# A change to a kernel

A Trainium2 kernel in raw Bass. Each change is traced through the code before it is run; then its result is given, and at the end why.

## The inputs

From the reference program:

~~~python
D_MODEL = 1024
BATCH = 1
SEQ = 1024
DEPTH = 1
DEC_BATCH = 8
DEC_SEQ = 1
PAST_LEN = 8192
PAGE_SIZE = 128
CHUNK = 128
A_WIDTH = D_MODEL
A_HEADS = 8
A_HEAD_DIM = A_WIDTH // A_HEADS
B_WIDTH = D_MODEL
B_GROUPS = 8
CONV_W = 3
FFN_HIDDEN = ((8 * D_MODEL // 3 + 255) // 256) * 256
EPS = 1e-6
IN_COLS = 2 * A_WIDTH + 3 * B_WIDTH + 2 * D_MODEL
SPLITS = (A_WIDTH, 2 * A_WIDTH, 2 * A_WIDTH + B_WIDTH, 2 * A_WIDTH + 2 * B_WIDTH,
          2 * A_WIDTH + 3 * B_WIDTH, 2 * A_WIDTH + 3 * B_WIDTH + D_MODEL)
kernel_name = "hybrid_sgu_shortconv_decoder_step"
_drawn_inputs = setup_inputs
def setup_inputs(seed: int = 0) -> dict:
    key = jax.random.key(seed)
    ks = jax.random.split(key, 24)
    f32 = jnp.float32
    nrm = lambda k, shape, s: (jax.random.normal(k, shape, f32) * s)
    gain = lambda k, shape: (1.0 + 0.05 * jax.random.normal(k, shape, f32))
    return {
        "x_prompt": nrm(ks[0], (BATCH, SEQ, D_MODEL), 1.0),
        "x_sample": nrm(ks[1], (DEC_BATCH, DEC_SEQ, D_MODEL), 1.0),
        "state_conv": nrm(ks[2], (DEPTH, DEC_BATCH, CONV_W - 1, B_WIDTH), 0.5),
        "mix_pre_g": gain(ks[3], (DEPTH, D_MODEL)),
        "mix_post_g": gain(ks[4], (DEPTH, D_MODEL)),
        "w_in": nrm(ks[5], (DEPTH, D_MODEL, IN_COLS), D_MODEL ** -0.5),
        "sgu_ln_g": gain(ks[6], (DEPTH, A_WIDTH)),
        "sgu_ln_b": nrm(ks[7], (DEPTH, A_WIDTH), 0.02),
        "w_s": nrm(ks[8], (DEPTH, A_HEADS, CHUNK, CHUNK), CHUNK ** -0.5),
        "b_s": 1.0 + nrm(ks[9], (DEPTH, A_HEADS, CHUNK), 0.1),
        "conv_w": nrm(ks[10], (DEPTH, CONV_W, B_WIDTH), CONV_W ** -0.5),
        "w_a_out": nrm(ks[11], (DEPTH, A_WIDTH, D_MODEL), A_WIDTH ** -0.5),
        "w_b_out": nrm(ks[12], (DEPTH, B_WIDTH, D_MODEL), B_WIDTH ** -0.5),
        "w_o": nrm(ks[13], (DEPTH, D_MODEL, D_MODEL), D_MODEL ** -0.5),
        "ffn_pre_g": gain(ks[14], (DEPTH, D_MODEL)),
        "ffn_post_g": gain(ks[15], (DEPTH, D_MODEL)),
        "w_gate": nrm(ks[16], (DEPTH, D_MODEL, FFN_HIDDEN), D_MODEL ** -0.5),
        "w_up": nrm(ks[17], (DEPTH, D_MODEL, FFN_HIDDEN), D_MODEL ** -0.5),
        "w_down": nrm(ks[18], (DEPTH, FFN_HIDDEN, D_MODEL), FFN_HIDDEN ** -0.5),
    }
def setup_inputs(seed=0):
    import zlib
    import numpy as np
    out = dict(_drawn_inputs(seed))
    spreads = {}
    factors = {'sgu_ln_b': 2.875}
    for name, (base, spread) in spreads.items():
        noise = np.random.default_rng([zlib.crc32(name.encode()), seed]).standard_normal(out[name].shape)
        drawn = base * np.exp(spread * noise) if base else spread * noise
        out[name] = __import__('jax').numpy.asarray(drawn.astype(out[name].dtype))
    for name, factor in factors.items():
        out[name] = (out[name] * factor).astype(out[name].dtype)
    return out
~~~

## The kernel

This version passes the check below. Parts that the changes do not touch are left out, as marked.

~~~python
from contextlib import ExitStack
import numpy as np
import concourse.bass as bass
from concourse import mybir
D = 1024
SEQ = 1024
NS = 8
KT = D // 128
FFN = 2816
EPS = 1e-6
SEED = float(0x5F3759DF - (1 << 22) - (1 << 30))
CS = 258
CP = 260
TOK = 4 * CS
MP = KT // 2
J = FFN // 256
COL_U, COL_V, COL_B, COL_C, COL_X, COL_RA, COL_RB = (i * D for i in range(7))
# ... lines 18 to 24 stand in the diff
LO_ORDER = [0, 2, 1, 3, 4, 5, 6]
# ... lines 26 to 39 stand in the diff
RUNS += [(B_F, only[0]), (B_UP0, only[0]), (B_F, only[1]), (B_UP0, only[1])]
RUNS += [(b, both) for b in range(B_F + 2, B_END - 1)]
RUNS += [(B_END - 1, only[0]), (B_END - 1, only[1])]
R_LAST = len(RUNS) - 2
BASE, FIRST_RUN, LAST_RUN, SIDX = [0], {}, {}, []
# ... lines 45 to 50 left out
PL_ACT, PL_DVE = [0], [0]
# ... lines 52 to 58 left out
STAGE = [RAW_SLOT[b] + 2 if b in RAW_SLOT else b % 2 for b in range(B_END)]
LOADS = [STAGE[:b + 1].count(STAGE[b]) for b in range(B_END)]
def done(run, i):
    return BASE[run] + i + 1
# ... lines 63 to 66 left out
    return done(run, max(i for i, n in enumerate(QORDER[b]) if n // 2 == pos // 2))
# ... lines 68 to 78 left out
def lo_at(b, pos):
    return HI_AT[b] + 1 + (pos if b in QORDER else LO_ORDER.index(pos))
def kps(b):
    n = max(b - B_D, 0) // MP
# ... lines 83 to 92 stand in the diff
HT_ORDER = (0, 2, 1, 3)
O_CHUNKS = [(1, 0), (0, 0), (1, 1), (0, 1)]
O_LOADS = [0, 2, 1, 3, 4, 5, 6, 7]
# ... lines 96 to 102 stand in the diff
def build(nc, x_prompt, x_sample, state_conv, mix_pre_g, mix_post_g, w_in, sgu_ln_g, sgu_ln_b, w_s,
          b_s, conv_w, w_a_out, w_b_out, w_o, ffn_pre_g, ffn_post_g, w_gate, w_up, w_down,
          y_prompt, y_sample, conv_prompt, conv_sample, v_sample):
    f32, f32r, i32 = mybir.dt.float32, mybir.dt.float32r, mybir.dt.int32
    ALU, ACT = mybir.AluOpType, mybir.ActivationFunctionType
    MUL, ADD, SUB = ALU.mult, ALU.add, ALU.subtract
# ... lines 109 to 114 stand in the diff
    ht_dram = nc.dram_tensor("ht_dram", [4, 3, 128, 2, MP, CS], f32, kind="Internal").ap()
    ctx = ExitStack()
    with ctx:
# ... lines 118 to 120 left out
        def at(name, offset, shape, dt=f32):
            return nc.alloc_sbuf_tensor_at(name, shape, dt, offset=offset)
# ... lines 123 to 126 left out
        tp_at = take(8 * 2 * 2 * MP * CP * 4)
# ... lines 128 to 130 left out
        q_at = take(4 * 2 * CS * 4)
        sa_at = take(2080)
        sb_at = take(4 * CS * 4)
# ... lines 134 to 143 stand in the diff
        hq = at("hq", g_at, [128, 4, 2, CS])
        ht = at("ht", g_at + 4 * 2 * CS * 4, [128, 4, 2, CS])
        h_first = at("h_first", g_at + 8 * 2 * CS * 4, [128, 4, 2, CS])
# ... lines 147 to 153 left out
        pre2_gain = at("pre2_gain", ring_at + 6 * 2048, [128, 8, 512])[:, 0::7]
# ... lines 155 to 157 left out
        s_b, s_c = s_bc[:, 0], s_bc[:, 1]
# ... lines 159 to 170 left out
        smp_o = at("smp_o", sa_at, [128, KT, 32 + NS], f32r)
# ... lines 172 to 186 left out
        ps = ctx.enter_context(nc.psum_tensor("ps", [128, 8, 512], f32))
        def reg(r, gs):
            return ps[:, 2 * r + gs.start:2 * r + gs.stop, 0:CS]
        def slot(s, part, gs=both, kp=slice(0, MP)):
# ... lines 191 to 196 stand in the diff
            return ps[:, b:b + 2, :].rearrange("p a (k c) -> p (a k) c", c=128)[:, :, 0:n]
# ... lines 198 to 201 left out
        def ring(t, b, pos, kp=MP):
            return t[:, places(b)[pos], 0:128 * kp].rearrange("p (k c) -> p k c", c=128)
        def home(t):
            tb = t // 2
            return tb % 2, tb // 2, 128 * (t % 2)
# ... lines 207 to 243 left out
        def w_ring(b, pos, kp=MP):
# ... lines 245 to 250 left out
        def raw_part(b, pos, kp=MP):
# ... lines 252 to 286 left out
        prod_done = sem("prod_done")
        s1_done, u1_done, u2_done, u3_done = sem("s1_done"), sem("u1_done"), sem("u2_done"), sem("u3_done")
        c11_done, c22_done, c12_done, c21_done = sem("c11_done"), sem("c22_done"), sem("c12_done"), sem("c21_done")
        pl_act, pl_dve = sem("pl_act"), sem("pl_dve")
        a_hi, a_lo = sem("a_hi"), sem("a_lo")
        a_gated = sem("a_gated")
        b_hi, b_lo = sem("b_hi"), sem("b_lo")
        tx_sum, tx_hi, tx_lo = sem("tx_sum"), sem("tx_hi"), sem("tx_lo")
        t_in = [sem(f"t_in{n}") for n in range(4)]
        total_in = [sem(f"total_in{t}") for t in range(4)]
# ... lines 297 to 299 left out
        b_ready = sem("b_ready")
# ... lines 301 to 303 left out
        gate_in, h_ready = [sem(f"gate_in{n}") for n in range(4)], sem("h_ready")
        h_hi, h_lo = sem("h_hi"), sem("h_lo")
        o_in = [sem(f"o_in{m}") for m in range(KT)]
        o_hi, o_lo = sem("o_hi"), sem("o_lo")
        o_full, o_sq, o_scaled, o_packed = sem("o_full"), sem("o_sq"), sem("o_scaled"), sem("o_packed")
        post_in, pre2_in = sem("post_in"), sem("pre2_in")
# ... lines 310 to 314 left out
        first_in, ht_ready, ht_saved = sem("first_in"), sem("ht_ready"), [sem(f"ht_saved{t}") for t in range(4)]
# ... lines 316 to 324 left out
        def _(pe):
# ... lines 326 to 331 left out
            def turn_norm(i):
                rows = rows_of(V_TILES[i])
                pe.wait_ge(x_scaled, i + 1)
# ... lines 335 to 341 stand in the diff
            def v_tile(i):
                t = V_TILES[i]
# ... lines 344 to 353 left out
            def xn_parts(t, k):
                if t == 8:
                    return smp_hi[:, k, :], smp_lo[:, k, :]
                b, gg, off = home(t)
# ... lines 358 to 362 left out
            def v_sample_tile():
                pe.wait_ge(xn_lo_done, 1)
                for low, k in V_STEPS:
                    x_h, x_l = xn_parts(8, k)
# ... lines 367 to 430 left out
            def half(r, i, pair, ready=None):
                b, gs = RUNS[r]
                n = QORDER[b][i]
                outs = [ps[:, 2 * pair + c, 0:CS] for c in range(gs.start, gs.stop)]
                for a in range(2):
                    pos = 2 * (n // 2) + a
                    pe.wait_ge(w_lo, lo_at(b, pos))
                    if ready:
                        pe.wait_ge(*ready(2 * a + n % 2))
                    w_h, w_l = w_ring(b, pos)
                    s = quarter_slot(b, 2 * a + n % 2)
                    for kp in range(kps(b)):
                        ins = three(outs, w_h[:, kp], w_l[:, kp],
                                    *([tp[:, s, part, c, kp, 0:CS] for c in range(gs.start, gs.stop)] for part in range(2)),
                                    a == 0 and kp == 0, a == 1 and kp == kps(b) - 1)
                ins.then_inc(prod_done, 1)
            def bank_free(r, pair):
                b = RUNS[r][0]
                if b in QORDER:
                    if b in BY_ACT:
                        pe.wait_ge(pl_act, PL_ACT[r] + PLAIN_BANK.index(pair) + 1)
                    else:
                        pe.wait_ge(pl_dve, PL_DVE[r] + PLAIN_BANK.index(pair) + 1)
                else:
                    pe.wait_ge({Z: u2_done, W: c22_done, Y: c12_done, X: c21_done}[pair], SIDX[r])
            def product(r, p):
                b, gs = RUNS[r]
                pe.wait_ge(w_lo, lo_at(b, p))
                if p == 4:
                    pe.wait_ge(s1_done, SIDX[r])
                elif p == 5:
                    pe.wait_ge(c11_done, SIDX[r])
                elif p == 6:
                    pe.wait_ge(u1_done, SIDX[r])
                elif RUNS[r - 1][0] != b:
                    bank_free(r - 1, PBANK[p])
                pair, s = PBANK[p], slots_of(b)[p]
                outs = [ps[:, 2 * pair + c, 0:CS] for c in range(gs.start, gs.stop)]
                w_h, w_l = w_ring(b, p)
                for kp in range(kps(b)):
                    ins = three(outs, w_h[:, kp], w_l[:, kp],
                                *([tp[:, s, part, n, kp, 0:CS] for n in range(gs.start, gs.stop)] for part in range(2)),
                                kp == 0, kp == kps(b) - 1)
                ins.then_inc(prod_done, 1)
# ... lines 475 to 513 left out
            for r in range(B_C, B_A):
                for p in range(7):
# ... lines 516 to 518 left out
                    if r == B_RA + 1 and p == 5:
                        pe.wait_ge(tail_ready, KT)
                        pe.wait_ge(c22_done, SIDX[r])
                        pe.transpose(ps[0:(2 + NS) * KT, 2 * W, 0:128], tail[:, :, :].rearrange("p j m -> p (j m)"), ident[:, :]) \
                            .then_inc(tail_turned, 1)
            for i in range(4):
                bank_free(B_A - 1, PLAIN_BANK[i])
                half(B_A, i, PLAIN_BANK[i], lambda q: (a_lo, (2, 1, 3, 4)[q]))
            for r in range(B_A + 1, B_B):
                for p in range(7):
# ... lines 529 to 544 stand in the diff
                        rows, w = ((32 + NS, w_h), (NS, w_l))[part]
                        for n in range(2):
                            ins = pe.matmul(ps[0:rows, O_BANK[i] + n, :], smp_o[:, k, 0:rows], w[n],
# ... lines 548 to 554 stand in the diff
                    ins.then_inc(o_full, 1)
            def turn_x1n(i):
# ... lines 557 to 560 left out
                for k in range(KT):
# ... lines 562 to 568 stand in the diff
                        bank_free(B_F - 1, pair)
                    o_part(i, j, k)
            for i in range(2, 9):
# ... lines 572 to 578 stand in the diff
                    pe.wait_ge(o_scaled, i - 2)
                for j, k in enumerate(O_LOADS):
# ... lines 581 to 661 left out
        def _(sp):
# ... lines 663 to 733 left out
            SPILL = (0, 3, 1, 2)
            for b in range(B_C + 1, B_RA):
                mp, kind = (b - B_C) // 3, (b - B_C) % 3
                if kind == 2:
                    for i, n in enumerate(SPILL):
# ... lines 739 to 755 stand in the diff
                for i, n in enumerate(SPILL):
# ... lines 757 to 766 left out
            for b in range(B_A, B_F):
                if b == B_A + 1:
                    sp.wait_ge(prod_done, BASE[B_A + 1])
# ... lines 770 to 772 left out
                if b == B_B - 1:
                    for i, n in enumerate((3, 0, 2)):
                        sp.wait_ge(prod_done, done(b, i))
                        ob_load(n)
                if b + 1 < B_F:
                    gate_load(b + 1)
# ... lines 779 to 786 stand in the diff
                if i >= 2:
# ... lines 788 to 793 left out
            def x1_save(i):
                t = O_TILES[i]
# ... lines 796 to 807 stand in the diff
                res_load(i + 2)
# ... lines 809 to 815 left out
            for i, n in enumerate(QORDER[B_UP0]):
                sp.wait_ge(pl_dve, PL_DVE[LAST_RUN[B_UP0]] + i + 1)
                sp.dma_start(hid_dram[n, 0, :, :, 0, :], q[:, n]).then_inc(hid_saved[n], 16)
            def spill_hidden(j, i):
                n = SPILL[i]
                sp.wait_ge(hid_ready, 4 * (j - 1) + i + 1)
                k = max(k for k in range(3) if K_FIRST[k] <= j)
                sp.dma_start(hid_dram[n, k, :, :, j - K_FIRST[k], :], hq[:, n]).then_inc(hid_saved[n], 16)
# ... lines 824 to 830 stand in the diff
                sp.wait_ge(prod_done, free)
                for gg in range(2):
                    sp.dma_start(slot_f(s, 1, both, slice(0, kp))[:, gg], src[:, gg, 0:kp, :]).then_inc(counted, 16)
            def t_load(n, i, free):
# ... lines 835 to 841 stand in the diff
                last = b + 1 in (B_D, B_D + MP, B_D + 2 * MP)
                if b + 2 < B_END and not last:
# ... lines 844 to 877 left out
            def x1_load(u):
                if u == SAMPLES:
                    dst, src = y_rows[u][0:NS, :], x1_dram[8, 0:NS, :]
# ... lines 881 to 916 left out
        def _(pool):
# ... lines 918 to 933 left out
            def rest(b, p):
                kp = kps(b)
# ... lines 936 to 942 left out
                pool.tensor_tensor(lo, src, hi.bitcast(f32), SUB).then_inc(w_lo, 1)
            def prepare(b):
                for p in range(4) if b in QORDER else LO_ORDER:
                    rest(b, p)
            for b in range(B_F):
                prepare(b)
            for i, m in enumerate(O_LOADS):
                pool.wait_ge(o_hi, i + 1)
                pool.tensor_tensor(w_o_lo[m], w_o_raw[m], w_o_hi[m].bitcast(f32), SUB).then_inc(o_lo, 1)
            pool.wait_ge(h_hi, 16)
# ... lines 953 to 962 stand in the diff
                if e not in FIRST_SQUARES:
# ... lines 964 to 969 left out
                    pool.tensor_tensor(total, total, ysq(n % 2)[:, gs], ADD).then_inc(y_added, 1)
# ... lines 971 to 995 left out
            for v in range(0, 18, 3):
# ... lines 997 to 1003 left out
                pool.tensor_tensor(y, y, y_tmp[v // 3 % 2][0:rows, :], ADD).then_inc(y_pool, 1)
# ... lines 1005 to 1010 left out
        def total_samples(n):
            return tp_f[SLOT_A[4 + n]][:, 1, :, :, 256:CS]
        def hi_tokens(s, gg):
# ... lines 1014 to 1027 stand in the diff
            act.activation(warm, eps, ACT.Gelu_apprx_tanh)
            def square(i):
                rows = rows_of(V_TILES[i])
# ... lines 1031 to 1035 left out
            def wv_split(k):
                act.wait_ge(wv_in[k], 16)
                act.activation(wv_hi_t[:, k, :], gv[:, k, :], ACT.Copy).then_inc(wv_hi, 1)
# ... lines 1039 to 1044 left out
            def hi(b, p):
                kp = kps(b)
# ... lines 1047 to 1062 left out
            def prepare(b, first=0, last=7):
                for p in range(first, min(last, 4 if b in QORDER else 7)):
                    hi(b, p)
            def s1(r):
                gs = RUNS[r][1]
                act.wait_ge(prod_done, done(r, 0))
                if SIDX[r] > 1:
                    act.wait_ge(c21_done, SIDX[r] - 1)
                act.activation(s_a[:, gs], reg(Z, gs), ACT.Copy).then_inc(s1_done, 1)
# ... lines 1072 to 1158 left out
            for r in range(B_RA, B_A):
                last = r == B_A - 1
# ... lines 1161 to 1192 left out
                else:
                    prepare(r + 1, 6)
# ... lines 1195 to 1201 stand in the diff
            prepare(B_A + 1, 3)
            for r in range(B_A + 1, B_B):
                s1(r)
# ... lines 1205 to 1209 left out
                else:
# ... lines 1211 to 1213 left out
                    prepare(r + 1, 1, 2)
# ... lines 1215 to 1245 stand in the diff
                return g[0:rows_of(O_TILES[i]), :, b, gg, off:off + 128]
            def o_sqrt(i, col, counted):
                rows = rows_of(O_TILES[i])
                act.wait_ge(counted, 2 * i + 1)
                act.activation(small[0:rows, 24 + col:25 + col], small[0:rows, col:col + 1], ACT.Sqrt,
                               bias=eps[0:rows], scale=1.0 / D).then_inc(counted, 1)
            def o_square(i):
# ... lines 1253 to 1259 stand in the diff
            def x1_square(i):
# ... lines 1261 to 1265 left out
            def x1n_keep(i):
# ... lines 1267 to 1274 left out
                else:
                    b, gg, off = home(t)
                    dst = g[:, :, b, gg, off:off + 128]
# ... lines 1278 to 1350 left out
            def silu(n, ready, r):
                act.wait_ge(ready, SIDX[r])
                act.activation(q[:, n], q[:, n], ACT.Silu).then_inc(silu_ready, 1)
# ... lines 1354 to 1360 stand in the diff
            def t_begin(n, r, nb):
                s1(r)
# ... lines 1363 to 1387 left out
            def sq_gain(e):
# ... lines 1389 to 1395 left out
                if e in FIRST_SQUARES:
                    dst = ysum(b)
                else:
                    dst = ysq(n % 2)
                    if n >= 2:
                        act.wait_ge(y_added, n - 1)
                act.activation(dst[:, gs], g[:, m, b, gs], ACT.Square).then_inc(y_sq, 1)
                if e != 18:
                    gain(e)
            def gain(e):
                m, b, gs = y_event(e)
                act.activation(g[:, m, b, gs], g[:, m, b, gs], ACT.Copy, scale=par[:, P_OUT + m:P_OUT + m + 1]).then_inc(y_gained, 1)
            def down_copy(r, i):
# ... lines 1409 to 1415 stand in the diff
                if mp == 0:
                    for i, s in enumerate((7, 1, 2, 3)):
# ... lines 1418 to 1474 left out
        def _(dve):
# ... lines 1476 to 1577 left out
            def sums(b, i):
                if b in QORDER:
                    return
                kp, p = kps(b), (1, 3, 4, 5)[i]
                dve.wait_ge(prod_done, freed(b, p))
                dve.wait_ge(stage_in[STAGE[b]], 16 * LOADS[b])
                a11, a12, a21, a22 = (quarter(STAGE[b], k_odd, m_odd)[:, 0:kp] for k_odd, m_odd in ((0, 0), (1, 0), (0, 1), (1, 1)))
                out = ring(ring_f, b, p, kp)
                if i == 0:
                    ins = dve.tensor_tensor(out, a21, a22, ADD)
                elif i == 1:
                    dve.wait_ge(s_sum, SUM_BASE[b] + 1)
                    ins = dve.tensor_tensor(out, ring(ring_f, b, 1, kp), a11, SUB)
                elif i == 2:
                    ins = dve.tensor_tensor(out, a11, a21, SUB)
                else:
                    dve.wait_ge(s_sum, SUM_BASE[b] + 2)
                    ins = dve.tensor_tensor(out, a12, ring(ring_f, b, 3, kp), SUB)
                ins.then_inc(s_sum, 1)
            def c11(r, dst):
                gs = RUNS[r][1]
                dve.wait_ge(prod_done, done(r, 2))
                dve.wait_ge(s1_done, SIDX[r])
                dve.tensor_tensor(dst, reg(Y, gs), s_a[:, gs], ADD).then_inc(c11_done, 1)
            def u1(r):
                gs = RUNS[r][1]
                dve.wait_ge(prod_done, done(r, 3))
                dve.wait_ge(c11_done, SIDX[r])
                dve.tensor_tensor(s_a[:, gs], reg(X, gs), s_a[:, gs], ADD).then_inc(u1_done, 1)
            def u3(r, dst):
                gs = RUNS[r][1]
                dve.wait_ge(u1_done, SIDX[r])
                dve.tensor_tensor(dst, reg(W, gs), s_a[:, gs], ADD).then_inc(u3_done, 1)
            def u2(r):
                gs = RUNS[r][1]
                dve.wait_ge(prod_done, done(r, 4))
                dve.wait_ge(u3_done, SIDX[r])
                dve.tensor_tensor(s_a[:, gs], reg(Z, gs), s_a[:, gs], ADD).then_inc(u2_done, 1)
            def c22(r, dst):
                gs = RUNS[r][1]
                dve.wait_ge(u2_done, SIDX[r])
                dve.tensor_tensor(dst, reg(W, gs), s_a[:, gs], ADD).then_inc(c22_done, 1)
            def c12(r, dst):
                gs = RUNS[r][1]
                dve.wait_ge(u3_done, SIDX[r])
                dve.wait_ge(prod_done, done(r, 5))
                dve.tensor_tensor(dst, reg(Y, gs), dst, ADD).then_inc(c12_done, 1)
            def c21(r, dst):
                gs = RUNS[r][1]
                dve.wait_ge(prod_done, done(r, 6))
                dve.tensor_tensor(dst, reg(X, gs), s_a[:, gs], ADD).then_inc(c21_done, 1)
# ... lines 1629 to 1769 left out
            def b_run(r, mp):
# ... lines 1771 to 1783 left out
                dve.wait_ge(b_ready, 4 * mp + 1)
                c22(r, s_b[:, :])
                sums(r + 1, 2)
                dve.wait_ge(c22_done, SIDX[r])
                dve.tensor_tensor(q[:, 3], s_b[:, :], q[:, 3], MUL).then_inc(b_ready, 1)
                c12(r, s_c[:, :])
# ... lines 1790 to 1799 stand in the diff
                x_run(B_C + 3 * mp + 1, mp)
# ... lines 1801 to 1824 left out
            for n, r in enumerate(range(B_RA, B_A)):
                last = r == B_A - 1
# ... lines 1827 to 1848 left out
            def a_plain(i):
                n = QORDER[B_A][i]
                dve.wait_ge(prod_done, done(B_A, i))
                dve.wait_ge(gate_in[n], 16)
                if i < 2:
                    dve.wait_ge(tx_sum, 7 + i)
                dve.tensor_tensor(g[:, n // 2, n % 2], reg(PLAIN_BANK[i], both), q[:, n], MUL).then_inc(pl_dve, 1)
            def a_gate(r, n, src, ready):
                mp = r - B_A
                dve.wait_ge(ready, SIDX[r])
                dve.wait_ge(gate_in[n], 16 * (mp + 1))
                dve.tensor_tensor(g[:, 2 * mp + n // 2, n % 2], src, q[:, n], MUL).then_inc(a_gated, 1)
# ... lines 1861 to 1867 stand in the diff
            at_rest(0)
# ... lines 1869 to 1880 left out
            for r in range(B_A + 1, B_B):
                last = r == B_B - 1
# ... lines 1883 to 1903 left out
                dve.wait_ge(a_gated, at_r + 2)
# ... lines 1905 to 1908 left out
                elif last:
                    b_rest(3)
# ... lines 1911 to 1932 stand in the diff
                y = small[0:rows, 21:22] if col < 9 else small[0:rows, 43 + i % 2:44 + i % 2]
                dve.wait_ge(ready, 2 * i + 1)
                dve.tensor_scalar(a, small[0:rows, col:col + 1], -0.5 / D, -0.5 * EPS, MUL, ADD)
                dve.wait_ge(ready, 2 * i + 2)
# ... lines 1937 to 1950 left out
            def x1_norm(i):
                rows = rows_of(O_TILES[i])
                dst, src = (t[0:rows, :].rearrange("p (n c) -> p n c", n=2) for t in (x1n_rows, res[i % 2]))
# ... lines 1954 to 1966 left out
            def o_fold(i):
                b, gg, off = home(O_TILES[7])
                low = g[0:NS, :, b, gg, off:off + 128]
                whole, part = (ps[p:p + NS, O_BANK[i]:O_BANK[i] + 2, :].rearrange("p a (k c) -> p (a k) c", c=128) for p in (0, 32))
# ... lines 1971 to 2027 left out
            def t_rest(n, s):
                ks = slice(0, kps(B_D + MP * n))
                dve.wait_ge(t_hi, 8 * n + T_HI.index(s) + 1)
                dve.tensor_tensor(slot(s, 1, both, ks), slot_f(s, 1, both, ks), slot_v(s, 0, both, ks), SUB).then_inc(t_lo, 1)
            def hidden_total(j, t, src):
# ... lines 2033 to 2041 stand in the diff
                r = FIRST_RUN[b]
# ... lines 2043 to 2059 left out
                def hidden(n, i, ready):
                    dve.wait_ge(silu_ready, 4 * (j - 1) + 1 + i)
                    dve.wait_ge(ready, SIDX[r + 1])
                    dve.tensor_tensor(hq[:, n], hq[:, n], q[:, n], MUL).then_inc(hid_ready, 1)
# ... lines 2064 to 2070 stand in the diff
                    dve.wait_ge(ft_hi, 4)
                    dve.wait_ge(f_hi, 8)
# ... lines 2073 to 2098 left out
            def down_add(r, i):
# ... lines 2100 to 2103 left out
                part = g[:, n // 2, n % 2]
# ... lines 2105 to 2158 left out
            def y_root_of(n):
                base, sq, inv_y, tmp = y_small(n)
# ... lines 2161 to 2166 left out
                dve.scalar_tensor_tensor(inv_y, tmp, 1.5, inv_y, ADD, MUL).then_inc(y_rooted, 1)
                dve.wait_ge(y_rooted, n + 1)
            def y_unit(v):
# ... lines 2170 to 2173 left out
                y = y_rows[u][0:rows, cols]
                dve.scalar_tensor_tensor(y, ps[0:rows, y_bank(v), :], y_scale_of(u), y, MUL, ADD).then_inc(y_done, 1)
# ... lines 2176 to 2182 stand in the diff
                if last:
                    t_rest(1, 5)
# ... lines 2185 to 2230 left out
~~~

## The check

Each version is built for the chip and then run in the instruction-level simulator with its race detector on. The run must end, and the outputs must be finite and agree with the reference within bounds. A version can fail by a data race, a semaphore race, a deadlock, NaN or inf, wrong values, a read of memory that it has not written, or a refusal by the build. The simulator fills memory that was never written with NaN and refuses most reads of bytes that still belong to an earlier tile.

## Change 1, to the kernel above

~~~diff
--- before.py
+++ after.py
@@ -18,7 +18,10 @@
 X, Y, Z, W = 0, 1, 2, 3
 PBANK = [Z, W, Y, X, Z, Y, X]
 PLAIN_BANK = [Z, W, Y, X]
-SLOT_A = [7, 5, 6, 0, 4, 1, 2, 3]
+SLOT_A = [6, 0, 1, 7, 2, 3, 4, 5]
+SLOT_M = [2, 0, 1, 6, 3, 4, 7, 5]
+SLOTS_M = [SLOT_M[s] for s in (0, 4, 2, 5, 6, 3, 7)]
+H_SLOT = [0, 2, 3, 1]
 SLOTS_A = [SLOT_A[s] for s in (0, 4, 2, 5, 6, 3, 7)]
 SLOTS_B = [4, 0, 6, 1, 2, 7, 3]
 SUM_AT = {1: 1, 3: 2, 4: 3, 5: 4}
@@ -26,14 +29,14 @@
 TURNED = [4, 5, 6, 0, 1, 2, 3]
 B_U, B_C, B_RA, B_RB, B_A, B_B, B_F = 0, 4, 16, 20, 24, 28, 32
 B_UP0 = B_F + 1
-RAW_SLOT = {B_F: 0, B_UP0: 3}
-RAW_HALF = {B_F: 0, B_UP0: 1}
+RAW_SLOT = {B_F: 0, B_UP0: 1}
+RAW_HALF = {B_F: 0, B_UP0: 0}
 B_D = B_F + 2 * J
 B_END = B_D + 3 * MP
 K_FIRST = [0, J - 2 * MP, J - MP, J]
 FIRST_HALF_EVEN = (0, 2, 1, 3)
 QORDER = {0: (1, 0, 3, 2), 1: (0, 1, 2, 3), B_A: FIRST_HALF_EVEN}
-QORDER.update({b: (1, 3, 0, 2) for b in range(B_B, B_F + 2)})
+QORDER.update({b: (1, 3, 0, 2) for b in (B_B, B_F, B_UP0)})
 QORDER.update({b: FIRST_HALF_EVEN for b in (B_D, B_D + MP, B_D + 2 * MP)})
 both, only = slice(0, 2), (slice(0, 1), slice(1, 2))
 RUNS = [(b, both) for b in range(B_F)]
@@ -83,10 +86,12 @@
     return K_FIRST[n + 1] - K_FIRST[n] if b >= B_D else MP
 def ht_set(j):
     return (1, 0)[j] if j < 2 else j
+def h_order(mp):
+    return QORDER[B_B] if mp == 0 else (0, 3, 1, 2)
 def slots_of(b):
-    return SLOTS_A if b < B_B else SLOTS_B
+    return SLOTS_A if b < B_B else SLOTS_M if b < B_F else SLOTS_B
 def quarter_slot(b, q):
-    return SLOT_A[q] if b < B_B else q + 4
+    return SLOT_A[q] if b < B_B else SLOT_M[q] if b < B_F else q + 4
 T_HI = (5, 4, 6, 0, 7, 1, 2, 3)
 V_TILES = [8, 0, 1, 2, 3, 4, 5, 6, 7]
 V_STEPS = [(0, 0), (0, 1), (1, 0), (0, 2), (1, 1), (0, 3), (1, 2), (0, 4), (1, 3), (0, 5), (0, 6), (1, 4), (0, 7), (1, 5), (1, 6), (1, 7)]
@@ -96,7 +101,7 @@
 O_TILES = [2, 3, 8, 0, 1, 6, 7, 4, 5]
 O_TURNS = {(3, 2): 0, (4, 1): 1, (5, 1): 2, (5, 6): 3, (6, 5): 4, (7, 5): 5, (8, 5): 6}
 O_BANK = [4, 2, 0] * 3
-O_SLOT = {1: 5, 3: 7, 5: 4, 7: 6}
+O_SLOT = {1: 4, 3: 7, 5: 6, 7: 5}
 O_RING = {2: 4, 4: 0, 6: 2}
 P_OUT, P_CONV, P_LN = 0, KT, 4 * KT
 P_ROWS = 5 * KT
@@ -109,6 +114,7 @@
     AX = mybir.AxisListType.X
     x1_dram = nc.dram_tensor("x1_dram", [9, 128, D], f32, kind="Internal").ap()
     ob_dram = nc.dram_tensor("ob_dram", [4, 128, 2, MP, CS], f32, kind="Internal").ap()
+    bt_dram = nc.dram_tensor("bt_dram", [4, 128, 2, MP, CS], f32, kind="Internal").ap()
     ra_dram = nc.dram_tensor("ra_dram", [MP, 128, 4, 2, CS], f32, kind="Internal").ap()
     rb_dram = nc.dram_tensor("rb_dram", [MP, 128, 4, 2, CS], f32, kind="Internal").ap()
     hid_dram = nc.dram_tensor("hid_dram", [4, 3, 128, 2, MP, CS], f32, kind="Internal").ap()
@@ -134,10 +140,11 @@
         slot_bytes = 2 * 2 * MP * CP * 4
         tp = at("tp", tp_at, [128, 8, 2, 2, MP, CP], f32r)
         tp_f = [at(f"tp_f{s}", tp_at + s * slot_bytes, [128, 2, 2, MP, CP]) for s in range(8)]
-        wv_hi_t = at("wv_hi_t", tp_at + slot_bytes, [128, KT, D], f32r)
-        wv_lo_t = at("wv_lo_t", tp_at + slot_bytes + KT * D * 4, [128, KT, D], f32r)
+        wv_hi_t = at("wv_hi_t", tp_at + min(SLOT_A[4:]) * slot_bytes, [128, KT, D], f32r)
+        wv_lo_t = at("wv_lo_t", tp_at + min(SLOT_A[4:]) * slot_bytes + KT * D * 4, [128, KT, D], f32r)
         spare_at = tp_at + SLOT_A[1] * slot_bytes
         c_in = at("c_in", spare_at, [128, 2, 2 + SEQ])
+        bt = at("bt", spare_at + 8 * (2 + SEQ) + 16, [128, 4, 2, CS])
         g = at("g", g_at, [128, KT, 2, 2, CS])
         gv = at("gv", g_at, [128, KT, D])
         mix_s = at("mix_s", g_at + KT * D * 4, [128, KT, NS])
@@ -191,6 +198,8 @@
             return tp[:, s, part, gs, kp, 0:CS]
         def slot_f(s, part, gs=both, kp=slice(0, MP)):
             return tp_f[s][:, part, gs, kp, 0:CS]
+        def h_of(n, part, mp):
+            return tp[:, H_SLOT[mp], part, :, n, 0:CS]
         def slot_v(s, part, gs=both, kp=slice(0, MP)):
             return slot(s, part, gs, kp).bitcast(f32)
         def bank_pair(b, n=128):
@@ -335,7 +344,7 @@
                 if i >= 2:
                     pe.wait_ge(xn_lo_done, i - 1)
                 for k in range(KT):
-                    at_k = k ^ 1 if i else k
+                    at_k = k ^ 1 if i and not home(V_TILES[i])[0] else k
                     ins = pe.transpose(ps[:, xn_bank(i) + k // 4, 128 * (at_k % 4):128 * (at_k % 4) + rows],
                                        x_norm[i % 2][0:rows, 128 * k:128 * k + 128], ident[0:rows, 0:rows])
                 ins.then_inc(norm_turned, 1)
@@ -529,16 +538,19 @@
                     if r == B_A + 1 and p in (1, 3, 4, 6):
                         pe.wait_ge(tx_lo, (1, 3, 4, 6).index(p) + 5)
                     product(r, p)
-            for r in range(B_B, B_F):
-                for i in range(4):
-                    bank_free(r - 1, PLAIN_BANK[i])
-                    half(r, i, PLAIN_BANK[i], (lambda q: (b_lo, (3, 1, 4, 2)[q])) if r == B_B else None)
+            for i in range(4):
+                bank_free(B_B - 1, PLAIN_BANK[i])
+                half(B_B, i, PLAIN_BANK[i], lambda q: (b_lo, (3, 1, 4, 2)[q]))
+            for r in range(B_B + 1, B_F):
+                for p in range(7):
+                    if r == B_B + 1 and p in (1, 3, 4, 6):
+                        pe.wait_ge(b_lo, (1, 3, 4, 6).index(p) + 5)
+                    product(r, p)
             def o_part(i, j, k):
                 t, (a, kp) = O_TILES[i], (k % 2, k // 2)
                 if i < 2:
                     pe.wait_ge(o_lo, j + 1)
-                    if kp == MP - 1:
-                        pe.wait_ge(h_lo, 13 + a)
+                    pe.wait_ge(h_lo, 4 * kp + 4 if kp < MP - 1 else (15, 14)[a])
                 w_h, w_l = ([w[:, 512 * n:512 * n + 512] for n in range(2)] for w in (w_o_hi[k], w_o_lo[k]))
                 if t == 8:
                     for part in (1, 0) if j else (0, 1):
@@ -548,7 +560,7 @@
                                             start=j == 0 and part == 0, stop=j == KT - 1 and part == 0)
                 else:
                     b, gg, off = home(t)
-                    x_h, x_l = (tp[:, 2 * a + b, part, gg, kp, off:off + 128] for part in range(2))
+                    x_h, x_l = (tp[:, H_SLOT[kp], part, gg, 2 * a + b, off:off + 128] for part in range(2))
                     outs = [ps[:, O_BANK[i] + n, :] for n in range(2)]
                     ins = three(outs, x_h, x_l, w_h, w_l, j == 0, j == KT - 1)
                 if j == KT - 1:
@@ -562,7 +574,6 @@
                     ins = pe.transpose(ps[:, x1n_banks(i)[k // 4], 128 * (k % 4):128 * (k % 4) + rows],
                                        x1n_rows[0:rows, 128 * k:128 * k + 128], ident[0:rows, 0:rows])
                 ins.then_inc(x1n_turned, 1)
-            pe.wait_ge(h_lo, 12)
             for j, k in enumerate(O_LOADS):
                 for i, pair in ((0, Z), (1, Y)):
                     if j == 0:
@@ -572,7 +583,7 @@
                 if i == 2:
                     bank_free(B_F - 1, X)
                     bank_free(B_F - 1, W)
-                    pe.wait_ge(o_packed, 9)
+                    pe.wait_ge(o_packed, 17)
                 elif i == 3:
                     pe.wait_ge(h_lo, 16)
                 if i >= 3:
@@ -739,17 +750,27 @@
                         sp.wait_ge(b_ready, 4 * mp + i + 1)
                         sp.dma_start(ob_dram[n, :, :, mp, :], q[:, n]).then_inc(q_saved[n], 16)
                 load(b + 2)
+                if kind == 2:
+                    for i, t in enumerate(HT_ORDER):
+                        sp.wait_ge(ht_ready, 4 * mp + i + 1)
+                        sp.dma_start(bt_dram[t, :, :, mp, :], bt[:, t]).then_inc(ht_saved[t], 16)
             def ob_load(n):
                 sp.wait_ge(q_saved[n], 16 * MP)
-                sp.dma_start(slot_f(4 + n, 1), ob_dram[n]).then_inc(t_in[n], 16)
+                sp.dma_start(slot_f(SLOT_M[n], 1), ob_dram[n]).then_inc(t_in[n], 16)
+            def bt_load(t):
+                sp.wait_ge(ht_saved[t], 16 * MP)
+                sp.wait_ge(prod_done, done(B_B - 1, 3 + t))
+                sp.dma_start(slot_f(SLOT_M[4 + t], 1), bt_dram[t]).then_inc(total_in[t], 16)
             def gate_load(b, parts=None):
-                for i, n in enumerate(parts or (SPILL if B_A + 1 < b <= B_B else QORDER[b - 1])):
+                for i, n in enumerate(parts or (QORDER[b - 1] if b - 1 in QORDER else SPILL)):
                     if b == B_A:
                         sp.wait_ge(q_saved[n], 16 * 3 * MP)
                     elif b - 1 in QORDER:
                         sp.wait_ge(pl_dve, PL_DVE[b - 1] + i + 1)
                     else:
-                        sp.wait_ge(a_gated, 4 * (b - 2 - B_A) + i + 1)
+                        sp.wait_ge(a_gated, 4 * (b - 2 - B_A - (b > B_B)) + i + 1)
+                    if b == B_B:
+                        bt_load(i)
                     sp.dma_start(q[:, n], (ra_dram, rb_dram)[(b - B_A) // MP][b % MP, :, n]).then_inc(gate_in[n], 16)
             for b in range(B_RA, B_A):
                 spill = (ra_dram, rb_dram)[(b - B_RA) // MP]
@@ -779,8 +800,8 @@
             def o_load(m):
                 if m == 0:
                     sp.wait_ge(w_lo, HI_AT[B_F - 1])
-                elif m != 2:
-                    sp.wait_ge(prod_done, done(B_F - 1, {1: 1, 3: 1, 4: 2, 5: 3, 6: 3, 7: 3}[m]))
+                else:
+                    sp.wait_ge(prod_done, done(B_F - 1, {2: 1, 1: 3, 3: 4, 4: 4, 5: 5, 6: 6, 7: 6}[m]))
                 sp.dma_start(w_o_raw[m], w_o[0][128 * m:128 * m + 128, :]).then_inc(o_in[m], 16)
             def res_load(i):
                 t = O_TILES[i]
@@ -796,12 +817,12 @@
                 rows = rows_of(t)
                 sp.wait_ge(x1_done, i + 1)
                 sp.dma_start(x1_dram[t, 0:rows, :], res[i % 2][0:rows, :]).then_inc(x1_saved, 16)
-            sp.dma_start(pre2_gain, ffn_pre_g[0:1, :].to_broadcast((128, D)).rearrange("p (n c) -> p n c", n=2)).then_inc(pre2_in, 16)
             for m in O_LOADS:
                 o_load(m)
+            sp.dma_start(pre2_gain, ffn_pre_g[0:1, :].to_broadcast((128, D)).rearrange("p (n c) -> p n c", n=2)).then_inc(pre2_in, 16)
             res_load(0)
             res_load(1)
-            sp.wait_ge(pl_dve, PL_DVE[B_F])
+            sp.wait_ge(a_gated, 8 * (MP - 1))
             sp.dma_start(post_gain, mix_post_g[0:1, :].to_broadcast((128, D)).rearrange("p (n c) -> p n c", n=4)).then_inc(post_in, 16)
             for i in range(7):
                 x1_save(i)
@@ -824,7 +845,7 @@
             def spill_totals(j):
                 k = max(k for k in range(3) if K_FIRST[k] <= j)
                 for i, t in enumerate(HT_ORDER):
-                    sp.wait_ge(ht_ready, 4 * ht_set(j) + i + 1)
+                    sp.wait_ge(ht_ready, 4 * MP + 4 * ht_set(j) + i + 1)
                     sp.dma_start(ht_dram[t, k, :, :, j - K_FIRST[k], :], ht[:, t]).then_inc(ht_saved[t], 16)
             def operand_load(n, src, counted, s, free):
                 kp = kps(B_D + MP * n)
@@ -835,7 +856,7 @@
                 sp.wait_ge(hid_saved[i], 16 * K_FIRST[n + 1])
                 operand_load(n, hid_dram[i, n], t_in[i], 4 + i, free)
             def total_load(n, t, free):
-                sp.wait_ge(ht_saved[t], 16 * K_FIRST[n + 1])
+                sp.wait_ge(ht_saved[t], 16 * (MP + K_FIRST[n + 1]))
                 operand_load(n, ht_dram[t, n], total_in[t], t, free)
             EARLY = (B_D - 5, B_D + 1, B_D + MP + 1)
             for b in range(B_F + 2, B_END):
@@ -953,10 +974,10 @@
             pool.memset(smp_o[:, :, NS:32].bitcast(f32), 0.0).then_inc(o_packed, 1)
             for part, ready in enumerate((h_hi, h_lo)):
                 pool.wait_ge(ready, 16)
-                for a in range(2):
-                    for b in range(2):
-                        dst = smp_o[:, a::2, 32 * part:32 * part + NS].rearrange("p k (g b i) -> p g k b i", g=2, b=2)[:, :, :, b, :]
-                        pool.tensor_copy(dst, tp[:, 2 * a + b, part, :, :, 256:CS]).then_inc(o_packed, 1)
+                for k in range(KT):
+                    src = tp[:, H_SLOT[k // 2], part, :, 2 * (k % 2):2 * (k % 2) + 2, 256:CS]
+                    dst = smp_o[:, k, 32 * part:32 * part + NS].rearrange("p (g b i) -> p g b i", g=2, b=2)
+                    pool.tensor_copy(dst, src).then_inc(o_packed, 1)
             prepare(B_F)
             prepare(B_UP0)
             def sum_square(e):
@@ -1014,14 +1035,14 @@
             return tp[:, SLOT_A[s], 0, gg, :, 0:256].rearrange("p k (h d) -> p k h d", h=2)
         def xn_prompt(t, part):
             b, gg, off = home(t)
-            return tp[:, 0:6:5, part, gg, :, off:off + 128] if b else tp[:, 6:8, part, gg, :, off:off + 128]
+            return tp[:, 0:8:7, part, gg, :, off:off + 128] if b else tp[:, 1:7:5, part, gg, :, off:off + 128]
         def turned(bank):
             return bank_pair(bank).rearrange("p (k a) n -> p a k n", a=2)
         def x1n_part(a, b, gg):
             return g[:, a::2, b, gg]
         def x1n_both(a, b):
             return g[:, a::2, b].rearrange("p k g c -> p g k c")
-        H_STEPS = [(mp, n) for mp in range(MP) for n in QORDER[B_B]]
+        H_STEPS = [(mp, n) for mp in range(MP) for n in h_order(mp)]
         @block.scalar
         def _(act):
             act.wait_ge(consts, 3)
@@ -1195,7 +1216,10 @@
                 gate(2, c21_done, r)
             def b_split(n):
                 act.wait_ge(t_in[n], 16)
-                act.activation(slot(4 + n, 0), slot_f(4 + n, 1), ACT.Copy).then_inc(b_hi, 1)
+                act.activation(slot(SLOT_M[n], 0), slot_f(SLOT_M[n], 1), ACT.Copy).then_inc(b_hi, 1)
+            def bt_split(t):
+                act.wait_ge(total_in[t], 16)
+                act.activation(slot(SLOT_M[4 + t], 0), slot_f(SLOT_M[4 + t], 1), ACT.Copy).then_inc(b_hi, 1)
             at_split(3)
             prepare(B_A + 1, 0, 3)
             at_split(2)
@@ -1215,31 +1239,39 @@
                     b_split(2)
                     prepare(r + 1, 2)
             def h_split(mp, i):
-                n = QORDER[B_B][i]
+                n = h_order(mp)[i]
                 act.wait_ge(h_ready, 4 * mp + i + 1)
-                act.wait_ge(prod_done, BASE[B_B])
-                act.activation(slot(n, 0, both, mp), g[:, 2 * mp + n // 2, n % 2], ACT.Copy).then_inc(h_hi, 1)
+                act.wait_ge(prod_done, done(B_F - 1, mp - 1) if mp else done(B_B, 1))
+                act.activation(h_of(n, 0, mp), g[:, 2 * mp + n // 2, n % 2], ACT.Copy).then_inc(h_hi, 1)
             def o_split(m):
                 act.wait_ge(o_in[m], 16)
                 act.activation(w_o_hi[m], w_o_raw[m], ACT.Copy).then_inc(o_hi, 1)
-            for mp in range(MP):
-                b = B_B + mp
-                if b + 1 < B_F:
-                    h_split(mp, 0)
-                    h_split(mp, 1)
-                    prepare(b + 1, 0, 2)
-                    h_split(mp, 2)
-                    prepare(b + 1, 2)
-                    h_split(mp, 3)
-                else:
-                    o_split(0)
-                    o_split(2)
-                    for i in range(4):
-                        h_split(mp, i)
-                        if i:
-                            o_split((1, 3, 4)[i - 1])
-                    for m in (5, 6, 7):
-                        o_split(m)
+            bt_split(0)
+            prepare(B_B + 1, 0, 2)
+            bt_split(1)
+            prepare(B_B + 1, 2, 4)
+            bt_split(2)
+            prepare(B_B + 1, 4, 6)
+            bt_split(3)
+            prepare(B_B + 1, 6)
+            s1(B_B + 1)
+            for i in range(4):
+                h_split(0, i)
+            prepare(B_B + 2)
+            s1(B_B + 2)
+            prepare(B_B + 3)
+            s1(B_B + 3)
+            for mp in (1, 2):
+                for i in range(4):
+                    h_split(mp, i)
+            o_split(0)
+            o_split(2)
+            for i in range(4):
+                h_split(3, i)
+                if i:
+                    o_split((1, 3, 4)[i - 1])
+            for m in (5, 6, 7):
+                o_split(m)
             def squares_home(i):
                 t = O_TILES[i] if O_TILES[i] < 8 else O_TILES[8]
                 b, gg, off = home(t)
@@ -1253,7 +1285,7 @@
                 rows = rows_of(O_TILES[i])
                 act.wait_ge(o_full, i + 1)
                 if rows == NS:
-                    act.wait_ge(o_packed, 10)
+                    act.wait_ge(o_packed, 18)
                 src = ps[0:rows, O_BANK[i]:O_BANK[i] + 2, :].rearrange("p a (k c) -> p (a k) c", c=128)
                 act.activation(squares_home(i), src, ACT.Square, accum_out=small[0:rows, i:i + 1]).then_inc(o_sq, 1)
                 o_sqrt(i, i, o_sq)
@@ -1354,7 +1386,7 @@
             def t_split(n, s):
                 ks = slice(0, kps(B_D + MP * n))
                 if s < 4:
-                    act.wait_ge(total_in[s], 32 * (n + 1))
+                    act.wait_ge(total_in[s], 16 + 32 * (n + 1))
                 else:
                     act.wait_ge(t_in[s - 4], 16 + 32 * (n + 1))
                 act.activation(slot(s, 0, both, ks), slot_f(s, 1, both, ks), ACT.Copy).then_inc(t_hi, 1)
@@ -1409,7 +1441,7 @@
                 n = QORDER[B_D][i]
                 act.wait_ge(prod_done, done(r, i))
                 act.wait_ge(hid_saved[n], 16 * J)
-                act.wait_ge(ht_ready, 4 * J)
+                act.wait_ge(ht_ready, 4 * MP + 4 * J)
                 act.activation(g[:, n // 2, n % 2], reg(PLAIN_BANK[i], both), ACT.Copy).then_inc(pl_act, 1)
             for b in range(B_D, B_END - 1):
                 r, (kb, mp) = FIRST_RUN[b], divmod(b - B_D, MP)
@@ -1790,10 +1822,21 @@
                 sums(r + 1, 3)
                 dve.wait_ge(c12_done, SIDX[r])
                 dve.tensor_tensor(q[:, 1], s_c[:, :], q[:, 1], MUL).then_inc(b_ready, 1)
-                dve.wait_ge(b_ready, 4 * mp + 2)
+                dve.wait_ge(b_ready, 4 * mp + 3)
+                b_total(mp, 0, q[:, 1], q[:, 0])
+                b_total(mp, 2, q[:, 3], q[:, 1])
+                dve.wait_ge(ht_ready, 4 * mp + 1)
+                b_total(mp, 1, q[:, 3], bt[:, 0])
                 c21(r, s_b[:, :])
                 dve.wait_ge(c21_done, SIDX[r])
                 dve.tensor_tensor(q[:, 2], s_b[:, :], q[:, 2], MUL).then_inc(b_ready, 1)
+                dve.wait_ge(b_ready, 4 * mp + 4)
+                dve.wait_ge(ht_ready, 4 * mp + 3)
+                b_total(mp, 3, q[:, 2], bt[:, 1])
+            def b_total(mp, t, x, y):
+                if mp:
+                    dve.wait_ge(ht_saved[t], 16 * mp)
+                dve.tensor_tensor(bt[:, t], x, y, SUB).then_inc(ht_ready, 1)
             link(dve.memset(c_in[:, :, 0:2], 0.0))
             for mp in range(MP):
                 c_run(B_C + 3 * mp, mp)
@@ -1861,7 +1904,11 @@
             def b_rest(i):
                 n = QORDER[B_B][i]
                 dve.wait_ge(b_hi, i + 1)
-                dve.tensor_tensor(slot(4 + n, 1), slot_f(4 + n, 1), slot_v(4 + n, 0), SUB).then_inc(b_lo, 1)
+                dve.tensor_tensor(slot(SLOT_M[n], 1), slot_f(SLOT_M[n], 1), slot_v(SLOT_M[n], 0), SUB).then_inc(b_lo, 1)
+            def bt_rest(t):
+                s = SLOT_M[4 + t]
+                dve.wait_ge(b_hi, 5 + t)
+                dve.tensor_tensor(slot(s, 1), slot_f(s, 1), slot_v(s, 0), SUB).then_inc(b_lo, 1)
             at_total(3)
             a_rest(3)
             sums(B_A + 1, 0)
@@ -1911,22 +1958,67 @@
             dve.wait_ge(a_gated, 4 * (MP - 1))
             def h_rest(step):
                 mp, i = divmod(step, 4)
-                n = QORDER[B_B][i]
+                n = h_order(mp)[i]
                 dve.wait_ge(h_hi, step + 1)
-                dve.tensor_tensor(slot(n, 1, both, mp), g[:, 2 * mp + n // 2, n % 2], slot_v(n, 0, both, mp), SUB).then_inc(h_lo, 1)
-            for mp, r in enumerate(range(B_B, B_F)):
-                for i, n in enumerate(QORDER[r]):
-                    step, part, tmp = 4 * mp + i, g[:, 2 * mp + n // 2, n % 2], (s_b, s_c)[i % 2]
-                    dve.wait_ge(prod_done, done(r, i))
-                    dve.wait_ge(gate_in[n], 16 * (MP + mp + 1))
-                    if step >= 2:
-                        dve.wait_ge(h_ready, step - 1)
-                    dve.tensor_tensor(tmp, reg(PLAIN_BANK[i], both), q[:, n], MUL).then_inc(pl_dve, 1)
-                    dve.wait_ge(pl_dve, PL_DVE[r] + i + 1)
-                    dve.tensor_tensor(part, part, tmp, ADD).then_inc(h_ready, 1)
-                    if step:
-                        h_rest(step - 1)
-            h_rest(4 * MP - 1)
+                dve.tensor_tensor(h_of(n, 1, mp), g[:, 2 * mp + n // 2, n % 2], h_of(n, 0, mp).bitcast(f32), SUB).then_inc(h_lo, 1)
+            for i, n in enumerate(QORDER[B_B]):
+                part, tmp = g[:, n // 2, n % 2], (s_b, s_c)[i % 2]
+                dve.wait_ge(prod_done, done(B_B, i))
+                dve.wait_ge(gate_in[n], 16 * (MP + 1))
+                if i >= 2:
+                    dve.wait_ge(h_ready, i - 1)
+                dve.tensor_tensor(tmp, reg(PLAIN_BANK[i], both), q[:, n], MUL).then_inc(pl_dve, 1)
+                dve.wait_ge(pl_dve, PL_DVE[B_B] + i + 1)
+                dve.tensor_tensor(part, part, tmp, ADD).then_inc(h_ready, 1)
+                sums(B_B + 1, i)
+                bt_rest(i)
+            def b_gate(r, i, src, ready):
+                mp, n = r - B_B, (0, 3, 1, 2)[i]
+                part = g[:, 2 * mp + n // 2, n % 2]
+                dve.wait_ge(ready, SIDX[r])
+                dve.wait_ge(gate_in[n], 16 * (MP + mp + 1))
+                dve.tensor_tensor(src, src, q[:, n], MUL).then_inc(a_gated, 1)
+                dve.wait_ge(a_gated, 4 * (MP + mp - 2) + i + 1)
+                dve.tensor_tensor(part, part, src, ADD).then_inc(h_ready, 1)
+            for mp, r in enumerate(range(B_B + 1, B_F), 1):
+                last = r == B_F - 1
+                sums(r + 1, 0)
+                dve.wait_ge(h_ready, 4 * mp)
+                if last:
+                    for step in range(4, 9):
+                        h_rest(step)
+                c11(r, s_b[:, :])
+                b_gate(r, 0, s_b[:, :], c11_done)
+                u1(r)
+                u3(r, s_c[:, :])
+                sums(r + 1, 1)
+                if mp == 1:
+                    h_rest(0)
+                    h_rest(1)
+                elif last:
+                    h_rest(9)
+                    h_rest(10)
+                u2(r)
+                dve.wait_ge(h_ready, 4 * mp + 1)
+                c22(r, s_b[:, :])
+                sums(r + 1, 2)
+                b_gate(r, 1, s_b[:, :], c22_done)
+                if mp == 1:
+                    h_rest(2)
+                    h_rest(3)
+                elif last:
+                    h_rest(11)
+                    h_rest(12)
+                c12(r, s_c[:, :])
+                sums(r + 1, 3)
+                b_gate(r, 2, s_c[:, :], c12_done)
+                if last:
+                    h_rest(13)
+                dve.wait_ge(h_ready, 4 * mp + 2)
+                c21(r, s_b[:, :])
+                b_gate(r, 3, s_b[:, :], c21_done)
+            h_rest(14)
+            h_rest(15)
             def o_root(i, col, ready):
                 rows = rows_of(O_TILES[i])
                 a, w = (small[0:rows, n:n + 1] for n in (20, 22))
@@ -2033,9 +2125,9 @@
                 at_set = 4 * ht_set(j)
                 x, y = ((src[:, 1], src[:, 0]), (src[:, 3], ht[:, 0]), (src[:, 3], src[:, 1]), (src[:, 2], ht[:, 1]))[t]
                 if at_set:
-                    dve.wait_ge(ht_saved[t], 4 * at_set)
+                    dve.wait_ge(ht_saved[t], 16 * MP + 4 * at_set)
                 if t in (1, 3):
-                    dve.wait_ge(ht_ready, at_set + HT_ORDER.index(t - 1 if t == 1 else 1) + 1)
+                    dve.wait_ge(ht_ready, 4 * MP + at_set + HT_ORDER.index(t - 1 if t == 1 else 1) + 1)
                 dve.tensor_tensor(ht[:, t], x, y, SUB).then_inc(ht_ready, 1)
             for j in range(1, J):
                 b = B_F + 2 * j
@@ -2064,7 +2156,7 @@
                 last = j == J - 1
                 sums(b + 2, 0)
                 if j > 1:
-                    dve.wait_ge(ht_ready, 4 * ht_set(j - 1) + 4)
+                    dve.wait_ge(ht_ready, 4 * MP + 4 * ht_set(j - 1) + 4)
                     for n in range(4):
                         dve.wait_ge(hid_saved[n], 16 * j)
                 else:
@@ -2176,7 +2268,7 @@
             t_end(0, FIRST_RUN[B_D])
             for n in range(4):
                 dve.wait_ge(hid_saved[n], 16 * J)
-                dve.wait_ge(ht_saved[n], 16 * J)
+                dve.wait_ge(ht_saved[n], 16 * (MP + J))
             for b in range(B_D + 1, B_D + MP):
                 r, m, last = FIRST_RUN[b], 2 * (b - B_D), b == B_D + MP - 1
                 sums(b + 1, 0)
~~~

### Trace

1. The hunks in order.
   - Slot maps: `SLOT_A`, `SLOT_M`, `SLOTS_M`, `H_SLOT`, and the `RAW_SLOT`/`RAW_HALF` staging of B_F and B_UP0.
   - Of runs B_B to B_B+3, `QORDER` keeps only B_B plain, so runs B_B+1 to B_B+3 become seven-product runs. `h_order`, `slots_of`, `quarter_slot` and `O_SLOT` follow.
   - New DRAM `bt_dram`; `wv_hi_t`/`wv_lo_t` move; new SBUF `bt` in the spare slot; `h_of` added.
   - PE: transpose column swap, B_B loops, `o_part` waits and operands, `o_packed` 9 to 17.
   - SP: `bt` spills on `ht_saved`, `bt_load` on `total_in`, gate waits, `o_load` waits, `pre2_gain` moved, `ht_*` counts offset.
   - Pool: `smp_o` copies, eight per part.
   - ACT: `xn_prompt`, `bt_split`, new `h_split` order, offsets.
   - DVE: `b_total`, `bt_rest`, `b_gate`, new `h_rest` schedule, offsets.

2. Slot maps by hand. `SLOTS_A` = [6,2,1,3,4,7,5] and leaves out slot 0. `SLOTS_M` = [2,3,1,4,7,6,5] and also leaves out slot 0. In roles, `SLOTS_M` is q0, t0, q2, t1, t2, q3, t3, the same roles as `SLOTS_B`.

3. Are the B_B operands loaded over live ones? In run B_B-1, `ob_load` takes n = 3, 0, 2 after products 0, 1, 2. It writes slots 6, 2, 1, and those products read slots 6, 2, 1. n = 1 goes to slot 0 after all of B_A. `bt_load(t)` waits `done(B_B - 1, 3 + t)`; products 3 to 6 read slots 3, 4, 7, 5, and `SLOT_M[4 + t]` is 3, 4, 7, 5. These agree.

4. `b_lo` counts. `b_rest` runs n = 1, 3, 0, 2, giving q1:1, q3:2, q0:3, q2:4, which is `(3, 1, 4, 2)[q]`. `bt_rest(t)` gives 5+t. Products 1, 3, 4, 6 wait 5, 6, 7, 8 and read slots 3, 4, 7, 5. Closed.

5. Totals. `b_total` computes t0 = q1-q0, t2 = q3-q1, t1 = q3-t0, t3 = q2-t1, the formulas in `hidden_total`. `ht_ready` order is 0, 2, 1, 3, which is `HT_ORDER`. t1 waits `4 * mp + 1` and t3 waits `4 * mp + 3`. The values are right.

6. H placement. mp 0 goes to slot 0 after `done(B_B, 1)`; the halves for n = 1 and 3 are the ones reading quarter 1. mp 1, 2, 3 go to slots 2, 3, 1 after products 0, 1, 2 of B_F-1, which read slots 2, 3, 1. `o_part` reads `H_SLOT[kp]` with index 2a+b; `g` index 2mp + n//2 at k = 2kp+a with n = 2a+b agrees.

7. `h_lo` for O. Steps 13 to 16 are mp 3 in order n = 0, 3, 1, 2. Tiles 2 and 3 have b = 1: a = 0 needs n = 1 (15th), a = 1 needs n = 3 (14th). `(15, 14)[a]` fits. For mp 0 to 2 the wait 4kp+4 covers all four.

8. `o_packed`: 1 memset, 8 copies of hi, 8 of lo, so 17; the later wait becomes 18 with one more increment. Source [128,2,2,8] and destination [128,2,2,8] match.

9. `o_load`: `O_SLOT` m = 1, 3, 5, 7 in slots 4, 7, 6, 5 waits on products 3, 4, 5, 6, which read slots 4, 7, 6, 5. For the ring ones, `places` is not printed; the waits 1, 4, 6 fit `TURNED`, where places 4,5 / 0,1 / 2,3 hold positions 0,1 / 3,4 / 5,6. The move of `pre2_gain` behind these waits fits place 6. The loads of the raw blocks to slots 0 and 1 lie in omitted lines and decide nothing here.

10. DVE deadlock? `b_gate` increments `a_gated` to 4(MP+mp-2)+i+1: mp = 1 starts at 12, continuing the 12 from the A runs. `gate_load(B_B+2)` waits 4(b-2-B_A-1) = 12 plus i+1, that is 13 and up, correct. At mp = 3, `h_rest(4..8)` needs `h_hi` 5 to 9; ACT's splits for mp 1 and 2 need only products 0 and 1 of B_F-1 and `h_ready` up to 12, produced in the mp = 2 run. `h_rest(13)` needs h_split(3,1), whose `h_ready` 14 comes from `b_gate(r, 1)` earlier. No cycle.

11. Space of `bt`. A slot is 2·2·4·260·4 = 16640 bytes. `c_in` takes 8·1026 = 8208; `bt` starts at 8224 and takes 4·2·258·4 = 8256, ending at 16480. It fits. `wv` from slot 2 takes 65536 of the 66560 bytes of slots 2 to 5.

12. Lifetime of `bt`: its spare slot is `SLOT_A[1]` = 0. Part 1 of slot 0 is bytes 8320 to 16640, so `bt` lies almost wholly in it. Half B_A with n = 1 reads `tp[:, 0, part, ...]` for both parts (`quarter_slot(B_A, 1)` = 0). The A operand must therefore be written over `bt` before that half.

13. What orders that write after the SP reads of `bt`? The reads are `sp.dma_start(bt_dram[t, :, :, mp, :], bt[:, t]).then_inc(ht_saved[t], 16)`. For mp 0 to 2 their completion is waited by `b_total` of the next mp (`16 * mp`, at most 48). The mp = 3 transfer raises `ht_saved` to 64, and the first wait for 64 is in `bt_load`, called from `gate_load(B_B)`. That call is made at b = B_B-1, after run B_A has already consumed the overwritten slot 0.

14. Could an omitted line wait on it? Before the change `ht_saved` was first raised by the FFN spill, and the diff adds no wait among the A-operand writers, so an unchanged line in this phase could not wait for it. `c_in` alone needed only its readers' order. Could a later SP transfer's semaphore stand in? The Trainium skill's DMA page says completion is not FIFO per issuing engine and that two DMAs on one queue are not ordered; only the full count of that transfer's own semaphore proves it. `q_saved` and the stage loads prove other transfers. The suspicion stands: the last four `bt` reads are unordered with the rewrite of slot 0.

15. Other places. The `ht_*` offsets of 4·MP, 16·MP and `16 + 32 * (n + 1)` match the 16 extra `ht_ready`, 64 extra `ht_saved` and 16 extra `total_in`. The `at_k` swap and `xn_prompt` strides give slots 0,7 for b = 1 and 1,6 for b = 0. Here a = 0 should be quarter 0 (slot 6) and a = 1 quarter 2 (slot 1), so b = 0 comes reversed and needs the k^1 swap. For b = 1 the order is quarter 1 (slot 0), quarter 3 (slot 7), unswapped. `k ^ 1 if i and not home(...)[0]` does exactly that.

16. Weighing: arithmetic, slots and counts agree throughout. The fault left is the missing completion wait between the mp = 3 `bt` spill and the A operand written into slot 0. The likely result is a reported data race, even though the transfer would usually be long finished. The writer itself is not printed, which leaves some doubt.

Verdict before the run: it fails with a data race (chance of passing: 40 in 100).

### Result

The version passed the check. It also gave the right result on a Trainium2 chip.

## Why change 1 passed

A near version failed with a data race:

~~~text
RaceCondition: Single-core race (core 0)
READ(tp_49) without proper synchronization with prior op WRITE(tp_f3_53) that updates raw_in33 to 16, but this READ only waited on raw_in33 >= 0. The prior op is SDMA packets on HWDGE queue of SP (qSPDynamicHW) engines 0,1,2,3,4,5,6,7,8,9,10,11,12,13,14,15 (#195 on engine 0).
Prior Instruction I-14029 :  SP DMACopy wait:S[o_full]>=7 out=[dt.float32@tp_f3_53_set+1040:[[4160, 128], [256, 4], [1, 256]]] in=[dt.float32@in_w_up_set:[[2816, 128], [720896, 4], [1, 256]]] queue=qSPDynamicHW mode=Copy oob_is_err=True cce_op=AluOpType.bypass single_packet=False ant_dge_precooked=True  update:S[raw_in33]+=16
[cut]
~~~

From that version to this one:

~~~diff
--- before.py
+++ after.py
@@ -30,6 +30,6 @@
 B_U, B_C, B_RA, B_RB, B_A, B_B, B_F = 0, 4, 16, 20, 24, 28, 32
 B_UP0 = B_F + 1
-RAW_SLOT = {B_F: 0, B_UP0: 3}
-RAW_HALF = {B_F: 0, B_UP0: 1}
+RAW_SLOT = {B_F: 0, B_UP0: 1}
+RAW_HALF = {B_F: 0, B_UP0: 0}
 B_D = B_F + 2 * J
 B_END = B_D + 3 * MP
~~~

The easiest break was the early `w_up` load into an operand slot. H used to be stored by quarter, `tp[:, 2 * a + b, part, gg, kp, ...]`. In `O_TILES` they are sixth and seventh, so `o_full` >= 7 freed that half.

Now `tp[:, H_SLOT[kp], part, gg, 2 * a + b, ...]` makes every prompt tile read all four H slots. The gg 1 halves are also read by tiles 4 and 5, which finish at `o_full` 8 and 9.

In the near version, I-14029 waits `S[o_full]>=7` and writes `tp_f3` from element 1040. Since 1040 = 4 * 260, that is part 0, gg 1. The message prints no reader instruction; likely it is an O matmul of tile 4 or 5.

`RAW_SLOT = {B_F: 0, B_UP0: 1}` with `RAW_HALF = {B_F: 0, B_UP0: 0}` puts the block in gg 0. Its prompt readers are tiles 2, 3, 0 and 1, done by `o_full` 5. The message's write pattern, `[256, 4], [1, 256]`, is 1024 contiguous elements, so over rows of 260 it also crosses the sample columns `256:CS`. The Pool copies of those columns are finished by then, because the PE waits `o_packed` 17 before the third tile.

The rule, free the half after its last reader, comes from the code and the message. Why slot 1 rather than slot 3 with half 0 was chosen is not shown; that combination is not run.

The trace in hindsight. Step 14 went wrong: "`q_saved` and the stage loads prove other transfers." The `bt` spill only reads `bt`. The Trainium skill's DMA page says that when a later descriptor on the same queue and engine completes, the earlier one has finished reading, though perhaps not writing. Each spill has 128 partitions outermost on both sides, so it uses 16 engines. The B_RA phase then issues later 128-partition SP transfers: the q spills counted in `q_saved`, and weight loads awaited through `stage_in` in `sums`. A full count of such a transfer covers the `bt` reads. The warnings that the step used concern an earlier write, or a later DMA on fewer engines; neither fits an earlier read on the same 16 engines.

Step 9 assumed that the raw blocks "decide nothing here". `RAW_HALF`, `O_TILES` and `home` were printed, and with the new `o_part` index they show that gg 1 is still read by tiles 4 and 5 after seven tiles. Step 7 checked H availability, but no step asked when H dies.

Step 8 gives a wrong shape. `256:CS` is 2 columns, and the 8 samples split as g = 2, b = 2, i = 2, so source and destination are [128,2,2,2], not [128,2,2,8]. They still match, and the counts 17 and 18 stand.

To carry over. When an operand's index order changes, recompute which tiles read each slot and half last, and compare that with the count awaited by any load reusing it. For a DMA's source, check whether a later awaited transfer on the same queue and engines already proves the read finished.
